# A change to a kernel

A Trainium2 kernel in raw Bass. Each change is traced through the code before it is run; then its result is given, and at the end why.

## The inputs

From the reference program:

~~~python
D_MODEL = 1024
BATCH = 1
SEQ = 128
DEPTH = 4
DEC_BATCH = 1
DEC_SEQ = 512
PAST_LEN = 128
GRID_W = 64
N_MIXERS = 3
N_HEADS = 16
N_KV_HEADS = 4
HEAD_DIM = D_MODEL // N_HEADS
Q_PER_KV = N_HEADS // N_KV_HEADS
QKV_DIM = (N_HEADS + 2 * N_KV_HEADS) * HEAD_DIM
WINDOW = 128
BLOCK = 128
ROPE_THETA = 10000.0
POOL_WINDOWS = (2, 4, 8, 16)
N_POOL_GROUPS = 4
POOL_GROUP_DIM = D_MODEL // N_POOL_GROUPS
N_FFT_GROUPS = 4
FFT_GROUP_DIM = D_MODEL // N_FFT_GROUPS
D_FF = ((8 * D_MODEL // 3 + 127) // 128) * 128
CONV_W = 3
EPS = 1e-6
NEG_INF = -1e30
N_ATTN_LAYERS = (DEPTH + 2) // 3
N_POOL_LAYERS = (DEPTH + 1) // 3
N_FFT_LAYERS = DEPTH // 3
kernel_name = 'hybrid_diffusion_prefix_trunk_step'
_drawn_inputs = setup_inputs
def setup_inputs(seed: int = 0) -> dict:
    key = jax.random.key(seed)
    ks = jax.random.split(key, 24)
    def nrm(k, shape, scale=1.0):
        return jax.random.normal(k, shape, jnp.float32) * scale
    cache_shape = (DEC_BATCH, N_ATTN_LAYERS, PAST_LEN, N_KV_HEADS, HEAD_DIM)
    return {
        'x_prompt': nrm(ks[0], (BATCH, SEQ, D_MODEL)),
        'x_sample': nrm(ks[1], (DEC_BATCH, DEC_SEQ, D_MODEL)),
        'cache_k': nrm(ks[2], cache_shape),
        'cache_v': nrm(ks[3], cache_shape),
        'c': nrm(ks[4], (DEC_BATCH, D_MODEL)),
        'c_ctx': nrm(ks[5], (D_MODEL,)),
        'norm_mix': 1.0 + nrm(ks[6], (DEPTH, D_MODEL), 0.1),
        'norm_ffn': 1.0 + nrm(ks[7], (DEPTH, D_MODEL), 0.1),
        'ada_w': nrm(ks[8], (DEPTH, D_MODEL, 6 * D_MODEL), 0.5 * D_MODEL ** -0.5),
        'ada_b': nrm(ks[9], (DEPTH, 6 * D_MODEL), 0.02),
        'attn_w_qkv': nrm(ks[10], (N_ATTN_LAYERS, D_MODEL, QKV_DIM), D_MODEL ** -0.5),
        'attn_q_norm': 1.0 + nrm(ks[11], (N_ATTN_LAYERS, HEAD_DIM), 0.1),
        'attn_k_norm': 1.0 + nrm(ks[12], (N_ATTN_LAYERS, HEAD_DIM), 0.1),
        'attn_sink': nrm(ks[13], (N_ATTN_LAYERS, N_HEADS)),
        'attn_w_o': nrm(ks[14], (N_ATTN_LAYERS, N_HEADS * HEAD_DIM, D_MODEL), (N_HEADS * HEAD_DIM) ** -0.5),
        'pool_w': nrm(ks[15], (N_POOL_LAYERS, N_POOL_GROUPS, POOL_GROUP_DIM, POOL_GROUP_DIM), POOL_GROUP_DIM ** -0.5),
        'pool_scale': 1.0 + nrm(ks[16], (N_POOL_LAYERS, D_MODEL), 0.1),
        'fnet_w': nrm(ks[17], (N_FFT_LAYERS, D_MODEL, D_MODEL), D_MODEL ** -0.5),
        'ffn_w_in': nrm(ks[18], (DEPTH, D_MODEL, 2 * D_FF), D_MODEL ** -0.5),
        'ffn_conv_w': nrm(ks[19], (DEPTH, CONV_W, 2 * D_FF), CONV_W ** -0.5),
        'ffn_conv_b': nrm(ks[20], (DEPTH, 2 * D_FF), 0.02),
        'ffn_w_out': nrm(ks[21], (DEPTH, D_FF, D_MODEL), D_FF ** -0.5),
    }
def setup_inputs(seed=0):
    import zlib
    import numpy as np
    out = dict(_drawn_inputs(seed))
    spreads = {}
    factors = {'cache_k': 3.174, 'attn_q_norm': 8.0, 'attn_sink': 8.0, 'ffn_conv_b': 5.079}
    for name, (base, spread) in spreads.items():
        noise = np.random.default_rng([zlib.crc32(name.encode()), seed]).standard_normal(out[name].shape)
        drawn = base * np.exp(spread * noise) if base else spread * noise
        out[name] = __import__('jax').numpy.asarray(drawn.astype(out[name].dtype))
    for name, factor in factors.items():
        out[name] = (out[name] * factor).astype(out[name].dtype)
    return out
~~~

## The kernel

This version passes the check below. Parts that the changes do not touch are left out, as marked.

~~~python
from contextlib import ExitStack
import numpy as np
import concourse.bass as bass
from concourse import mybir
F32 = mybir.dt.float32
F32R = mybir.dt.float32r
ALU = mybir.AluOpType
ACT = mybir.ActivationFunctionType
P = 128
D = 1024
KT = D // P
LAT, CTX = 512, 128
LAT0, CTX0 = 1, 514
NT = 644
NH = NT // 2
DEPTH = 4
KINDS = ("attn", "pool", "fnet", "attn")
HD = 64
NHEADS = 16
FF = 2816
FT = FF // P
HALF = FT // 2
AW = 256
NCH = 6 * D // AW
CT = AW // P
EPS = 1e-6
NEG = -1e30
WINDOWS = (2, 4, 8, 16)
REACH = 8
POOL_SPAN = [(max(P * b - REACH, 0), min(P * (b + 1) + REACH, LAT)) for b in range(LAT // P)]
POOL_AT = (0, P + REACH, P + REACH, 2 * P + 3 * REACH, 3 * P + 4 * REACH)
POOL_COLS = 4 * P + 4 * REACH
MIX_UNITS = {"attn": 20, "pool": 0, "fnet": 8}
FFN_UNITS = 2 * (2 * HALF + KT)
FIRST_CHUNKS = 2 * D // AW
SH0 = NT - 2
UNIT0 = [sum(MIX_UNITS[k] + FFN_UNITS for k in KINDS[:i]) for i in range(DEPTH + 1)]
SQ0 = [sum(2 * KT + (10 if k == "attn" else 0) for k in KINDS[:i]) for i in range(DEPTH)]
RMS0 = [sum(2 + (10 if k == "attn" else 0) for k in KINDS[:i]) for i in range(DEPTH)]
STREAMS = ((LAT0, LAT, 0), (CTX0, CTX, 1))
class Chain:
    def __init__(self, eng, sem):
        self.eng, self.sem, self.n, self.off = eng, sem, 0, 0
    def link(self, ins):
        self.n += 1
        ins.then_inc(self.sem, 1)
        self.eng.wait_ge(self.sem, self.n + self.off)
    def enter(self, i, per):
        self.off, self.start, self.per = i * per, self.n, per
    def leave(self, iterations):
        assert self.n - self.start == self.per
        self.off, self.n = 0, self.start + self.per * iterations
def build(nc, t):
    with ExitStack() as ctx:
        def sb(name, shape, dt=F32, stack=None):
            return (stack or ctx).enter_context(nc.sbuf_tensor(name, shape, dt))
        def sem(name):
            return ctx.enter_context(nc.semaphore(name))
# ... lines 59 to 63 left out
        w_lo = [sb(f"w_lo{s}", [P, HALF, P], F32R) for s in range(2)]
        ada_w = [sb(f"ada_w{s}", [P, KT, AW]) for s in range(2)]
        ada_rows = sb("ada_rows", [P, AW])
        cond = sb("cond", [P, KT, 32])
        cond_act = sb("cond_act", [P, KT, 32])
        mods = [sb(f"mods{s}", [P, 48, 2]) for s in range(2)]
        ada_bias = sb("ada_bias", [P, DEPTH, 48, 2])
        gains = sb("gains", [P, DEPTH, 2, KT, 2])
        gain_now = sb("gain_now", [P, KT, 2])
        pool_scale = sb("pool_scale", [P, KT, 2])
# ... lines 74 to 79 left out
        ones = sb("ones", [P, 1])
        two_heads = sb("two_heads", [P, 2])
        ident = sb("ident", [P, P])
        pick = sb("pick", [P, 2])
        eps = sb("eps", [P, 1])
        u_pad = [sb(f"u_pad{s}", [P, NT + 2]) for s in range(2)]
        rstd = sb("rstd", [P, NT])
# ... lines 87 to 136 left out
        ps = ctx.enter_context(nc.psum_tensor("ps", [P, 8, 512], F32))
        INV_LAT, INV_CTX = 4, 5
        SUMS = slice(256, 266)
        ADA_APART = ps[:, 6, 0:AW], ps[:, 7, 0:2 * CT]
        ADA_SHARED = ps[:, 7, 0:AW], ps[:, 7, AW:AW + 2 * CT]
        Q0, K0, V0 = 4, 2, 0
        const_in = sem("const_in")
        x_in = sem("x_in")
# ... lines 145 to 168 left out
        cond_made = sem("cond_made")
        ada_in = [sem(f"ada_in{s}") for s in range(2)]
        ada_mm = sem("ada_mm")
        ada_row = sem("ada_row")
        ada_col = sem("ada_col")
        ada_done = sem("ada_done")
# ... lines 175 to 207 left out
        def wait_taken(eng, u):
            eng.wait_ge(taken[u % 2], u // 2 + 1)
        def sq_base(layer, second):
            return SQ0[layer] + (KT + (10 if KINDS[layer] == "attn" else 0) if second else 0)
        def low_base(layer, second):
            return KT * (2 * layer + second - (layer > 1 or (layer == 1 and second)))
        def rms_base(layer, second):
            return RMS0[layer] + (1 + (10 if KINDS[layer] == "attn" else 0) if second else 0)
        def last_update(layer, second, kk):
            return UNIT0[layer] + (MIX_UNITS[KINDS[layer]] if second else 0) - KT + kk
        def explicit(layer, second):
            return KINDS[layer] in ("pool", "fnet") and not second
        def halves(ap):
            return ap.rearrange("p (a b) -> p a b", a=2)
        def z_product(s):
            return ps[:].rearrange("p b n -> p (b n)")[:, (4 + 2 * s) * 512:(4 + 2 * s) * 512 + 5 * P]
        def product(s):
            return ps[:, 2 * s:2 * s + 2, 0:NH]
        units = []
        for layer, kind in enumerate(KINDS):
# ... lines 228 to 234 left out
                units += [(KT, t["w_in"], (2 * layer + half) * 2 * HALF + n) for n in range(2 * HALF)]
                units += [(HALF, t["w_out"], (2 * layer + half) * KT + n) for n in range(KT)]
        assert len(units) == UNIT0[DEPTH]
        CONSTS = ((cond, "cond"), (ada_bias, "ada_bias"), (gains, "gains"), (pool_scale, "pool_scale"),
                  (pick, "pick"), (two_heads, "two_heads"), (ident, "ident"), (conv, "conv"),
                  (head_gain, "head_gain"), (sink, "sink"))
        JOINED = ((LAT0, CTX0 - LAT0, 0), (CTX0, CTX, 1))
        PADS = ((0, LAT0), (LAT0 + LAT, 1), (CTX0 + CTX, NT - CTX0 - CTX))
        N_SETUP = 5 + 2 * len(PADS)
        STAGE_IN = (5, 5, 5, 10)
        TOKEN_BLOCKS = [LAT0 + P * n for n in range(LAT // P)] + [CTX0]
        KEYS = ((128, 384), (0, 384), (0, 384), (0, 256), (128, 256))
        BLOCKS = ((1, 2, 3), (0, 1, 2, 3), (0, 1, 2, 3), (0, 1, 3), (1,))
        WORK = [(nb, tile) for nb in range(5) for tile in range(KT)]
        def chunk_of_work(layer, w):
            c = FIRST_CHUNKS + w // 2 - 1
            return c if layer == 0 and FIRST_CHUNKS <= c < NCH else None
        def out_bank(layer, w):
            return ps[:, 6 + (w % 2 if layer else 0), 0:P]
        block = ctx.enter_context(nc.Block())
        @block.sync
        def _(sp):
            def load_unit(u, par, k, src):
                if not isinstance(u, int) or u >= 2:
                    sp.wait_ge(lo_made, u - 1)
                sp.dma_start(w_raw[par][:, 0:k, :], src).then_inc(raw_in[par], 16)
            def load_units(u0, n):
                for u in range(u0, u0 + n):
                    k, arr, row = units[u]
                    load_unit(u, u % 2, k, arr[row].rearrange("p (k c) -> p k c", k=k))
            def load_chunk(c, par, src):
                if not isinstance(c, int) or c >= 2:
                    sp.wait_ge(ada_mm, c - 1)
                sp.dma_start(ada_w[par][:], src).then_inc(ada_in[par], 16)
            def chunk_rows(c):
                return t["ada_w"][c].rearrange("p (k c) -> p k c", k=KT)
            def looped(arr, k, row):
                return arr[bass.ds(row, 1)].rearrange("a p (k c) -> p (a k) c", k=k)
# ... lines 273 to 377 left out
        def _(pe):
            def unit(u, par, k, rhs, ready=None, prior=None, middle=None):
                pe.wait_ge(lo_made, u + 1)
                if prior is None or not isinstance(prior, int) or prior > 0:
                    pe.wait_ge(taken[par], prior)
                for kk in range(k):
                    if middle and kk == k // 2:
                        middle()
                    if ready:
                        ready(kk)
                    b_hi, b_lo = rhs(kk)
                    for n, (w, b) in enumerate(((w_hi, b_hi), (w_hi, b_lo), (w_lo, b_hi))):
                        for hf in range(2):
                            mm = pe.matmul(ps[:, 2 * par + hf, 0:NH], w[par][:, kk, :],
                                           b[:, hf * NH:(hf + 1) * NH],
                                           start=(kk == 0 and n == 0), stop=(kk == k - 1 and n == 2))
                mm.then_inc(unit_done, 1)
            def h_tiles(kk):
                return h_hi[:, kk, :], h_lo[:, kk, :]
            def f_tiles(kk):
                return f_hi[:, kk, :], f_lo[:, kk, :]
# ... lines 399 to 422 left out
            def block_sums(src, sel, cols):
                for tb in range(5):
                    at = TOKEN_BLOCKS[tb]
                    c0 = SUMS.start + 2 * tb
                    mm = pe.matmul(ps[:, INV_CTX, c0:c0 + cols], src[:, at:at + P], sel, start=True, stop=True)
                return mm
            def turn_back(r):
                pe.wait_ge(inv_made, r + 1)
                for tb in range(5):
                    out = ps[:, INV_LAT, tb * P:(tb + 1) * P] if tb < 4 else ps[:, INV_CTX, 0:P]
                    mm = pe.transpose(out, inv_wide[:, tb, :], ident[:])
                mm.then_inc(inv_turned, 1)
            def sum_squares(layer, second):
                m = 2 * layer + second
                pe.wait_ge(sq_added, (KT - 1) * (m + 1))
                if m:
                    pe.wait_ge(rstd_made, m)
                if second and KINDS[layer] == "attn":
                    pe.wait_ge(ol_made, 40 * (layer // 3 + 1))
                block_sums(sq_sum, ones[:], 1).then_inc(sum_done, 1)
            def sum_heads(layer, i):
                a = layer // 3
                pe.wait_ge(sq_made, SQ0[layer] + KT + i + 1)
                pe.wait_ge(rstd_made, 2 * layer + 1)
                if i:
                    pe.wait_ge(qk_normed, 10 * a + i)
                block_sums(sq[i % 2], two_heads[:], 2).then_inc(heads_summed, 1)
            def turn_heads(layer, i):
                turn_back(RMS0[layer] + 1 + i)
            def ada_multiply(c, par, turn, out=ADA_APART):
                pe.wait_ge(ada_in[par], turn * 16 + 16)
                if not isinstance(c, int) or c >= 1:
                    pe.wait_ge(ada_row, c)
                if out is ADA_SHARED:
                    pe.wait_ge(ada_done, c)
                for r in range(2):
                    for j in range(4):
                        mm = pe.matmul(out[0][32 * j:32 * j + 32, :], cond_act[:, 4 * r + j, :],
                                       ada_w[par][:, 4 * r + j, :], start=(r == 0), stop=(r == 1),
                                       skip_group_check=True)
                mm.then_inc(ada_mm, 1)
            def ada_turn(c, out=ADA_APART):
                pe.wait_ge(ada_row, c + 1)
                if not isinstance(c, int) or c >= 1:
                    pe.wait_ge(ada_done, c)
                for n in range(CT):
                    mm = pe.matmul(out[1][:, 2 * n:2 * n + 2], ada_rows[:, n * P:(n + 1) * P], pick[:],
                                   start=True, stop=True)
                mm.then_inc(ada_col, 1)
            pe.wait_ge(const_in, 16 * len(CONSTS))
            pe.wait_ge(setup_done, N_SETUP)
            pe.wait_ge(cond_made, 1)
            for c in range(FIRST_CHUNKS):
                ada_multiply(c, c % 2, c // 2)
                if c:
                    ada_turn(c - 1)
            ada_turn(FIRST_CHUNKS - 1)
            for layer, kind in enumerate(KINDS):
                u0 = UNIT0[layer]
                if explicit(layer, False):
                    sum_squares(layer, False)
                    turn_back(rms_base(layer, False))
                if kind == "attn":
# ... lines 486 to 523 left out
                    def turn(w):
                        nb, _ = WORK[w - w0]
                        for hd in range(2):
                            pe.wait_ge(p_ready, 2 * w + hd + 1)
                            if w == w0:
                                pe.wait_ge(qk_normed, 10 * (a + 1))
                            if w - w0 >= 1:
                                pe.wait_ge(pt_made, 2 * (w - 1) + hd + 1)
                            for b in BLOCKS[nb]:
                                mm = pe.transpose(ps[:, 4 + hd, b * P:(b + 1) * P],
                                                  prob[w % 3][:, hd, b * P:(b + 1) * P], ident[:])
                            mm.then_inc(t_done, 1)
# ... lines 536 to 550 left out
                    for w in range(w0, w0 + 42):
# ... lines 552 to 555 left out
                        if 1 <= w - w0 <= 40:
                            turn(w - 1)
                        c = chunk_of_work(layer, w)
                        if c is not None and w % 2 == 0:
                            ada_multiply(c, c % 2, c // 2, ADA_SHARED)
                        elif c is not None:
                            ada_turn(c, ADA_SHARED)
                    pe.wait_ge(ol_made, 40 * (a + 1))
                    for n in range(12, 20):
                        unit(u0 + n, n % 2, KT, h_tiles, None, (u0 + n) // 2)
# ... lines 566 to 646 left out
                for half in range(2):
# ... lines 648 to 652 left out
                    else:
                        unit(ub, 0, KT, h_tiles, None, ub // 2)
                        unit(ub + 1, 1, KT, h_tiles, None, ub // 2)
                    if not last:
                        ada_multiply(c0, 0, c0 // 2)
                    with pe.Fori(0, HALF // 2) as i:
                        for n in range(4):
                            u = ub + 2 + n
                            unit(i * 4 + u, n % 2, KT, h_tiles, None, i * 2 + u // 2)
                            if not last:
                                c = c0 + n // 2
                                if n % 2 == 0:
                                    ada_turn(i * 2 + c)
                                else:
                                    ada_multiply(i * 2 + (c + 1), (c + 1) % 2, i + (c + 1) // 2)
                    if not last:
                        ada_turn(c0 + HALF - 1)
                        ada_multiply(c0 + HALF, (c0 + HALF) % 2, (c0 + HALF) // 2)
                    def gated(kk):
                        pe.wait_ge(fl_made, fl0 + kk + 2)
                    unit(ub + 2 * HALF, 0, HALF, f_tiles, gated, (ub + 2 * HALF) // 2)
                    if not last:
                        ada_turn(c0 + HALF)
                    unit(ub + 2 * HALF + 1, 1, HALF, f_tiles, None, (ub + 2 * HALF) // 2)
                    with pe.Fori(0, KT // 2 - 1) as i:
                        for n in range(2):
# ... lines 679 to 681 left out
        def _(act):
            def split_hi(u, par, k, turn):
                if not isinstance(u, int) or u >= 2:
                    act.wait_ge(unit_done, u - 1)
                act.wait_ge(raw_in[par], turn * 16 + 16)
                act.activation(w_hi[par][:, 0:k, :], w_raw[par][:, 0:k, :], ACT.Copy).then_inc(hi_made, 1)
            def split_next(u):
                if u + 2 < len(units):
                    split_hi(u + 2, u % 2, units[u + 2][0], (u + 2) // 2)
# ... lines 691 to 701 left out
            def square(kk, src):
                dst = sq_sum if kk == 0 else sq[kk % 2]
                act.activation(dst[:], src, ACT.Square).then_inc(sq_made, 1)
# ... lines 705 to 713 left out
            def root(i, done, used, scale, cols):
                act.wait_ge(done, used)
                if i:
                    act.wait_ge(inv_made, i)
                act.activation(rms[:, :, 0:cols],
                               ps[:, INV_CTX, SUMS].rearrange("p (b c) -> p b c", c=2)[:, :, 0:cols], ACT.Sqrt,
                               bias=eps[:, 0:1], scale=scale).then_inc(rms_made, 1)
# ... lines 721 to 731 left out
            def norm(layer, second, first=0):
                m = 2 * layer + second
                if not explicit(layer, second):
                    gained(layer, second, range(first, KT))
                root(rms_base(layer, second), sum_done, m + 1, 1.0 / D, 1)
# ... lines 737 to 745 left out
            def high_tables(rows):
                for n in rows:
                    act.wait_ge(tab_in[0 if n < 4 else 1], 16)
                    act.activation(tab_hi[:, n, :], tab_raw[:, (n + 6) % 10, :], ACT.Copy).then_inc(tabh_made, 1)
            act.wait_ge(const_in, 16 * len(CONSTS))
            act.wait_ge(setup_done, N_SETUP)
            act.activation(cond_act[:], cond[:], ACT.Silu).then_inc(cond_made, 1)
            for u in range(2):
                split_hi(u, u, units[u][0], 0)
            for kk in range(KT):
# ... lines 756 to 801 left out
                    def out_hi(w):
                        nb, tile = WORK[w - w0]
                        act.wait_ge(o_done, w + 1)
                        act.activation(h_hi[:, tile, TOKEN_BLOCKS[nb]:TOKEN_BLOCKS[nb] + P],
                                       out_bank(layer, w), ACT.Copy).then_inc(oh_made, 1)
# ... lines 807 to 850 left out
                def up_step(u, par, half_u, pair, v, k_next):
                    isint = isinstance(v, int)
                    split_hi(u + 2, par, k_next, half_u + 1)
                    act.wait_ge(taken[par], half_u + 1)
                    act.wait_ge(conv_done, v + 1)
                    act.wait_ge(prod_made, pair + 1)
                    for at, n, cnd in STREAMS:
                        op = act.activation(u_pad[par][:, at + 1:at + 1 + n], scaled[par][:, at:at + n],
                                            ACT.Identity, bias=scaled[par][:, SH0 + cnd:SH0 + cnd + 1])
                    op.then_inc(u_padded, 1)
                    act.wait_ge(u_padded, v + 1)
                    act.wait_ge(cond_made, 1)
                    act.activation(conv_out[par][:], u_pad[par][:, 1:NT + 1], ACT.Identity,
                                   bias=conv[:, v, 3:4] if isint else conv[:, bass.ds(v, 1), 3],
                                   scale=conv[:, v, 1:2] if isint else conv[:, bass.ds(v, 1), 1]
                                   ).then_inc(conv_init, 1)
                    if par == 0:
                        act.wait_ge(conv_done, v + 3)
                        act.activation(gate_act[:], conv_out[0][:], ACT.Silu).then_inc(silu_made, 1)
# ... lines 870 to 905 left out
        def _(dve):
            own = Chain(dve, dve_own)
            def split_lo(u, par, k):
                dve.wait_ge(hi_made, u + 1)
                dve.tensor_tensor(w_lo[par][:, 0:k, :], w_raw[par][:, 0:k, :], w_hi[par][:, 0:k, :].bitcast(F32),
                                  ALU.subtract).then_inc(lo_made, 1)
            def split_next(u):
                if u + 2 < len(units):
                    split_lo(u + 2, u % 2, units[u + 2][0])
            def ada_copy(c, out=ADA_APART):
                dve.wait_ge(ada_mm, c + 1)
                if not isinstance(c, int) or c >= 1:
                    dve.wait_ge(ada_col, c)
                dve.tensor_copy(ada_rows[:], out[0]).then_inc(ada_row, 1)
            def ada_add(c, layer, tile, out=ADA_APART):
                dve.wait_ge(ada_col, c + 1)
                cols = out[1].rearrange("p (n c) -> p n c", c=2)
                if isinstance(tile, int):
                    sl = slice(tile, tile + CT)
                    dve.tensor_tensor(mods[layer % 2][:, sl, :], cols, ada_bias[:, layer, sl, :],
                                      ALU.add).then_inc(ada_done, 1)
                else:
                    dve.tensor_tensor(mods[layer % 2][:, bass.ds(tile, CT), :], cols,
                                      ada_bias[:, layer, bass.ds(tile, CT), :], ALU.add).then_inc(ada_done, 1)
            def invert(r, cols):
                dve.wait_ge(rms_made, r + 1)
                if r:
                    dve.wait_ge(inv_turned, r)
                dve.reciprocal(inv_rms[:, :, 0:cols], rms[:, :, 0:cols]).then_inc(inv_small, 1)
                dve.wait_ge(inv_small, r + 1)
                dve.tensor_copy(inv_wide[:].rearrange("p b (c n) -> p b c n", c=cols),
                                inv_rms[:, :, 0:cols].unsqueeze(3).broadcast_to((P, 5, cols, P // cols))
                                ).then_inc(inv_made, 1)
            def gain(layer, second):
                m = 2 * layer + second
                md = mods[layer % 2]
                dve.wait_ge(ada_done, NCH * (layer + 1) if m else FIRST_CHUNKS)
                sc = 32 if second else 8
                dve.scalar_tensor_tensor(gain_now[:], md[:, sc:sc + KT, :], 1.0,
                                         gains[:, layer, int(second), :, :], ALU.add, ALU.mult).then_inc(gain_made, 1)
                dve.wait_ge(gain_made, m + 1)
                if KINDS[layer] == "pool" and not second:
                    own.link(dve.tensor_tensor(pool_gate[:], md[:, 16:16 + KT, :], pool_scale[:], ALU.mult))
            def gained_low(layer, second, tiles):
                m = 2 * layer + second
                shift = 24 if second else 0
# ... lines 952 to 999 left out
            def rescale(u, par):
                dve.wait_ge(unit_done, u + 1)
                dve.tensor_tensor(halves(scaled[par][:]), product(par), halves(rstd[:]),
                                  ALU.mult).then_inc(taken[par], 1)
            def update(u, par, o, gate):
                dve.wait_ge(unit_done, u + 1)
                for at, n, bank, col, cnd in ((1, NH - 1, 0, 1, 0), (NH, LAT + 1 - NH, 1, 0, 0),
                                              (CTX0, CTX, 1, CTX0 - NH, 1)):
                    if isinstance(o, int):
                        xt, gt = x[:, o, at:at + n], gate[:, o, cnd:cnd + 1]
                    else:
                        xt = x[:, bass.ds(o, 1), at:at + n].rearrange("p a n -> p (a n)")
                        gt = gate[:, bass.ds(o, 1), cnd]
                    op = dve.scalar_tensor_tensor(xt, ps[:, 2 * par + bank, col:col + n], gt, xt,
                                                  ALU.mult, ALU.add)
                op.then_inc(taken[par], 1)
            dve.wait_ge(const_in, 16 * len(CONSTS))
            own.link(dve.tensor_scalar(neg_sink[:], sink[:], -1.0, None, ALU.mult))
            dve.tensor_scalar(sink_col[:], sink[:], HD ** 0.5, None, ALU.mult).then_inc(sink_scaled, 1)
            for u in range(2):
                split_lo(u, u, units[u][0])
            for c in range(FIRST_CHUNKS):
                ada_copy(c)
                if c:
                    ada_add(c - 1, 0, CT * (c - 1))
            ada_add(FIRST_CHUNKS - 1, 0, CT * (FIRST_CHUNKS - 1))
            for layer, kind in enumerate(KINDS):
                u0 = UNIT0[layer]
                def split_tables(rows):
                    for n in rows:
                        dve.wait_ge(tabh_made, n + 1)
                        dve.tensor_tensor(tab_lo[:, n, :], tab_raw[:, (n + 6) % 10, :], tab_hi[:, n, :].bitcast(F32),
                                          ALU.subtract).then_inc(tabl_made, 1)
# ... lines 1033 to 1041 left out
                if kind == "attn":
# ... lines 1043 to 1095 left out
                    def normed(w):
                        nb, _ = WORK[w - w0]
                        lo, hi = KEYS[nb]
                        hi = 512 if nb < 4 else hi
                        dve.wait_ge(exp_made, 2 * w + 2)
                        st = stat[:, w % 2, :, :]
                        own.link(dve.reciprocal(st[:, :, 5:6], st[:, :, 2:3]))
                        for hd in range(2):
                            dve.tensor_scalar(prob[w % 3][:, hd, lo:hi], prob[w % 3][:, hd, lo:hi],
                                              st[:, hd, 5:6], None, ALU.mult).then_inc(p_ready, 1)
                    def out_lo(w):
                        nb, tile = WORK[w - w0]
                        cols = slice(TOKEN_BLOCKS[nb], TOKEN_BLOCKS[nb] + P)
                        dve.wait_ge(oh_made, w + 1)
                        dve.tensor_tensor(h_lo[:, tile, cols], out_bank(layer, w),
                                          h_hi[:, tile, cols].bitcast(F32), ALU.subtract).then_inc(ol_made, 1)
                    for w in range(w0, w0 + 43):
                        if w < w0 + 40:
                            masked(w)
                        if 1 <= w - w0 <= 40:
                            normed(w - 1)
                        if w - w0 >= 3:
                            out_lo(w - 3)
                        c = chunk_of_work(layer, w - 1)
                        if c is not None and w % 2:
                            ada_copy(c, ADA_SHARED)
                        elif c is not None:
                            ada_add(c, 0, CT * c, ADA_SHARED)
                    for n in range(12, 20):
                        if n == 19:
                            gain(layer, True)
# ... lines 1127 to 1166 left out
                last = layer + 1 == DEPTH
                if kind == "attn":
                    dve.wait_ge(out_sent, 32 * (layer // 3 + 1))
                def up_step(u, par, v, pair, tile, k_next, c=None, c_tile=None, c_end=None, c_end_tile=None):
                    isint = isinstance(v, int)
                    cw = (lambda n: conv[:, v, n:n + 1]) if isint else (lambda n: conv[:, bass.ds(v, 1), n])
                    rescale(u, par)
                    split_lo(u + 2, par, k_next)
                    dve.wait_ge(conv_init, v + 1)
                    own.link(dve.scalar_tensor_tensor(conv_out[par][:], u_pad[par][:, 0:NT], cw(0),
                                                      conv_out[par][:], ALU.mult, ALU.add))
                    dve.scalar_tensor_tensor(conv_out[par][:], u_pad[par][:, 2:NT + 2], cw(2), conv_out[par][:],
                                             ALU.mult, ALU.add).then_inc(conv_done, 1)
                    if par == 0:
                        if c is not None:
                            ada_copy(c)
                    else:
                        dve.wait_ge(silu_made, pair + 1)
                        dve.wait_ge(conv_done, v + 3)
                        dve.wait_ge(fl_made, pair + 1)
                        dve.tensor_tensor(prod[:], gate_act[:], conv_out[1][:], ALU.mult).then_inc(prod_made, 1)
                        dve.wait_ge(prod_made, pair + 2)
                        if isint:
                            fh, fl = f_hi[:, tile, :], f_lo[:, tile, :]
                        else:
                            fh, fl = (ff[:, bass.ds(tile, 1), :].rearrange("p a n -> p (a n)") for ff in (f_hi, f_lo))
                        own.link(dve.tensor_scalar(fh, prod[:], 1.0, None, ALU.mult))
                        dve.tensor_tensor(fl, prod[:], fh.bitcast(F32), ALU.subtract).then_inc(fl_made, 1)
                        if c is not None:
                            ada_add(c, layer + 1, c_tile)
                        if c_end is not None:
                            ada_copy(c_end)
                for half in range(2):
                    ub = u0 + MIX_UNITS[kind] + half * (2 * HALF + KT)
                    v0 = (2 * layer + half) * 2 * HALF
                    ch = half * NCH // 2
                    c0 = NCH * (layer + 1) + ch
                    with dve.Fori(0, HALF // 2) as i:
                        own.enter(i, 6)
                        for n in range(4):
                            up_step(i * 4 + (ub + n), n % 2, i * 4 + (v0 + n), i * 2 + (v0 + n) // 2,
                                    i * 2 + n // 2, KT, None if last else i * 2 + (c0 + n // 2),
                                    i * (2 * CT) + CT * (ch + n // 2))
                    own.leave(HALF // 2)
                    for n in range(2 * HALF - 2, 2 * HALF):
                        c = c0 + HALF - 1
                        up_step(ub + n, n % 2, v0 + n, (v0 + n) // 2, n // 2, HALF, None if last else c,
                                CT * (ch + HALF - 1), None if last else c + 1)
                    ud = ub + 2 * HALF
                    for n in range(2):
                        update(ud + n, n, n, gate)
                        split_next(ud + n)
                        if n == 0 and not last:
                            ada_add(c0 + HALF, layer + 1, CT * (ch + HALF))
                    with dve.Fori(0, KT // 2 - 2) as i:
                        for n in range(2):
                            update(i * 2 + (ud + 2 + n), n, i * 2 + (2 + n), gate)
# ... lines 1224 to 1232 left out
def shape_constants():
# ... lines 1234 to 1259 left out
    ch = np.arange(256)
    ang = 2 * np.pi * ((ch[:, None] * ch[None]) % 256) / 256
    dft[0:2] = np.concatenate([np.cos(ang), np.sin(ang)], 1).reshape(2, P, 512)
    ang = 2 * np.pi * ((p[:, None] * p[None]) % CTX) / CTX
    dft_ctx = (np.concatenate([np.cos(ang), -np.sin(ang)], 1) / np.sqrt(CTX * 256.0)).astype(f)
    pick = np.zeros((P, 2), f)
    for j in range(4):
        pick[32 * j, 0] = pick[32 * j + 1, 1] = 1.0
    return {
        "rope_cos": np.cos(angle).astype(f), "rope_sin": (sign * np.sin(angle)).astype(f), "band": band,
        "pool_tab": pool.transpose(1, 0, 2), "dft": dft, "dft_ctx": dft_ctx, "pick": pick,
        "two_heads": (p[:, None] // HD == np.arange(2)[None]).astype(f), "ident": np.eye(P, dtype=f),
    }
def lay_out(i):
    def token_columns(lat, ctx_rows):
        out = np.zeros((P, KT, NT), np.float32)
        for rows, at in ((lat, LAT0), (ctx_rows, CTX0)):
            out[:, :, at:at + len(rows)] = rows.T.reshape(KT, P, len(rows)).transpose(1, 0, 2)
        return out
    def unit_rows(w, k):
        lead = w.shape[:-2]
        n = w.shape[-1] // P
        w = w.reshape(lead + (k, P, n, P))
        w = np.moveaxis(w, (-2, -3), (len(lead), len(lead) + 1))
        return w.reshape(-1, P, k * P)
    def column(v):
        v = v.reshape(v.shape[:-1] + (-1, P))
        return np.moveaxis(v, -1, 0)
    def twice(v):
        return np.repeat(v[..., None], 2, -1)
    cond = np.zeros((P, KT, 32), np.float32)
    cond[:, :, 0] = i["c"][0].reshape(KT, P).T
    cond[:, :, 1] = i["c_ctx"].reshape(KT, P).T
    heads = [8 * (tl // 4) + 4 * hd + tl % 4 for tl in range(KT) for hd in range(2)]
    qcols = np.concatenate([np.arange(HD * h, HD * h + HD) for h in heads])
    cols = np.concatenate([np.arange(D + 256, D + 512), np.arange(D, D + 256), qcols])
# ... lines 1296 to 1299 left out
    head_gain = np.stack([np.tile(i["attn_q_norm"], (1, 2)), np.tile(i["attn_k_norm"], (1, 2))], -1)
# ... lines 1301 to 1321 left out
def kernel(**inputs):
# ... lines 1323 to 1328 left out
    t = {k[3:]: nc.dram_tensor(k, v.shape, F32, kind="ExternalInput").ap() for k, v in arrays.items()}
    for name, shape in (("y", (P, KT, NT)), ("new_k", (2, P, 2, CTX)), ("new_v", (2, P, 2, CTX))):
        t[name] = nc.dram_tensor(f"out_{name}", shape, F32, kind="ExternalOutput").ap()
# ... lines 1332 to 1338 left out
~~~

## The check

Each version is built for the chip and then run in the instruction-level simulator with its race detector on. The run must end, and the outputs must be finite and agree with the reference within bounds. A version can fail by a data race, a semaphore race, a deadlock, NaN or inf, wrong values, a read of memory that it has not written, or a refusal by the build. The simulator fills memory that was never written with NaN and refuses most reads of bytes that still belong to an earlier tile.

## Change 1, to the kernel above

~~~diff
--- before.py
+++ after.py
@@ -33,6 +33,8 @@
 MIX_UNITS = {"attn": 20, "pool": 0, "fnet": 8}
 FFN_UNITS = 2 * (2 * HALF + KT)
 FIRST_CHUNKS = 2 * D // AW
+COND_COLS = 62
+ROW_COLS = 32
 SH0 = NT - 2
 UNIT0 = [sum(MIX_UNITS[k] + FFN_UNITS for k in KINDS[:i]) for i in range(DEPTH + 1)]
 SQ0 = [sum(2 * KT + (10 if k == "attn" else 0) for k in KINDS[:i]) for i in range(DEPTH)]
@@ -64,8 +66,7 @@
         w_lo = [sb(f"w_lo{s}", [P, HALF, P], F32R) for s in range(2)]
         ada_w = [sb(f"ada_w{s}", [P, KT, AW]) for s in range(2)]
         ada_rows = sb("ada_rows", [P, AW])
-        cond = sb("cond", [P, KT, 32])
-        cond_act = sb("cond_act", [P, KT, 32])
+        cond_act = sb("cond_act", [P, KT, COND_COLS])
         mods = [sb(f"mods{s}", [P, 48, 2]) for s in range(2)]
         ada_bias = sb("ada_bias", [P, DEPTH, 48, 2])
         gains = sb("gains", [P, DEPTH, 2, KT, 2])
@@ -80,7 +81,7 @@
         ones = sb("ones", [P, 1])
         two_heads = sb("two_heads", [P, 2])
         ident = sb("ident", [P, P])
-        pick = sb("pick", [P, 2])
+        pick = sb("pick", [P, ROW_COLS])
         eps = sb("eps", [P, 1])
         u_pad = [sb(f"u_pad{s}", [P, NT + 2]) for s in range(2)]
         rstd = sb("rstd", [P, NT])
@@ -137,8 +138,8 @@
         ps = ctx.enter_context(nc.psum_tensor("ps", [P, 8, 512], F32))
         INV_LAT, INV_CTX = 4, 5
         SUMS = slice(256, 266)
-        ADA_APART = ps[:, 6, 0:AW], ps[:, 7, 0:2 * CT]
-        ADA_SHARED = ps[:, 7, 0:AW], ps[:, 7, AW:AW + 2 * CT]
+        ADA_APART = ps[:, 6, 0:AW], ps[:, 7, 0:CT * ROW_COLS]
+        ADA_SHARED = ps[:, 7, 0:AW], ps[:, 7, AW:AW + CT * ROW_COLS]
         Q0, K0, V0 = 4, 2, 0
         const_in = sem("const_in")
         x_in = sem("x_in")
@@ -235,7 +236,7 @@
                 units += [(KT, t["w_in"], (2 * layer + half) * 2 * HALF + n) for n in range(2 * HALF)]
                 units += [(HALF, t["w_out"], (2 * layer + half) * KT + n) for n in range(KT)]
         assert len(units) == UNIT0[DEPTH]
-        CONSTS = ((cond, "cond"), (ada_bias, "ada_bias"), (gains, "gains"), (pool_scale, "pool_scale"),
+        CONSTS = ((cond_act, "cond"), (ada_bias, "ada_bias"), (gains, "gains"), (pool_scale, "pool_scale"),
                   (pick, "pick"), (two_heads, "two_heads"), (ident, "ident"), (conv, "conv"),
                   (head_gain, "head_gain"), (sink, "sink"))
         JOINED = ((LAT0, CTX0 - LAT0, 0), (CTX0, CTX, 1))
@@ -248,7 +249,7 @@
         WORK = [(nb, tile) for nb in range(5) for tile in range(KT)]
         def chunk_of_work(layer, w):
             c = FIRST_CHUNKS + w // 2 - 1
-            return c if layer == 0 and FIRST_CHUNKS <= c < NCH else None
+            return c if layer == 0 and w % 2 == 0 and FIRST_CHUNKS <= c < NCH else None
         def out_bank(layer, w):
             return ps[:, 6 + (w % 2 if layer else 0), 0:P]
         block = ctx.enter_context(nc.Block())
@@ -449,34 +450,31 @@
                 block_sums(sq[i % 2], two_heads[:], 2).then_inc(heads_summed, 1)
             def turn_heads(layer, i):
                 turn_back(RMS0[layer] + 1 + i)
-            def ada_multiply(c, par, turn, out=ADA_APART):
+            def ada_multiply(batch, b, par, turn, out=ADA_APART):
                 pe.wait_ge(ada_in[par], turn * 16 + 16)
-                if not isinstance(c, int) or c >= 1:
-                    pe.wait_ge(ada_row, c)
-                if out is ADA_SHARED:
-                    pe.wait_ge(ada_done, c)
+                first = isinstance(b, int) and b == 0
+                if first and batch:
+                    pe.wait_ge(ada_row, batch)
+                    pe.wait_ge(ada_done, batch)
                 for r in range(2):
                     for j in range(4):
-                        mm = pe.matmul(out[0][32 * j:32 * j + 32, :], cond_act[:, 4 * r + j, :],
-                                       ada_w[par][:, 4 * r + j, :], start=(r == 0), stop=(r == 1),
+                        mm = pe.matmul(out[0][32 * j:32 * j + 32, :],
+                                       cond_act[:, 4 * r + j, bass.ds(b * 2, ROW_COLS)],
+                                       ada_w[par][:, 4 * r + j, :], start=(first and r == 0), stop=(r == 1),
                                        skip_group_check=True)
                 mm.then_inc(ada_mm, 1)
-            def ada_turn(c, out=ADA_APART):
-                pe.wait_ge(ada_row, c + 1)
-                if not isinstance(c, int) or c >= 1:
-                    pe.wait_ge(ada_done, c)
+            def ada_turn(batch, out=ADA_APART):
+                pe.wait_ge(ada_row, batch + 1)
                 for n in range(CT):
-                    mm = pe.matmul(out[1][:, 2 * n:2 * n + 2], ada_rows[:, n * P:(n + 1) * P], pick[:],
-                                   start=True, stop=True)
+                    mm = pe.matmul(out[1][:, n * ROW_COLS:(n + 1) * ROW_COLS], ada_rows[:, n * P:(n + 1) * P],
+                                   pick[:], start=True, stop=True)
                 mm.then_inc(ada_col, 1)
             pe.wait_ge(const_in, 16 * len(CONSTS))
             pe.wait_ge(setup_done, N_SETUP)
             pe.wait_ge(cond_made, 1)
             for c in range(FIRST_CHUNKS):
-                ada_multiply(c, c % 2, c // 2)
-                if c:
-                    ada_turn(c - 1)
-            ada_turn(FIRST_CHUNKS - 1)
+                ada_multiply(0, c, c % 2, c // 2)
+            ada_turn(0)
             for layer, kind in enumerate(KINDS):
                 u0 = UNIT0[layer]
                 if explicit(layer, False):
@@ -556,10 +554,10 @@
                         if 1 <= w - w0 <= 40:
                             turn(w - 1)
                         c = chunk_of_work(layer, w)
-                        if c is not None and w % 2 == 0:
-                            ada_multiply(c, c % 2, c // 2, ADA_SHARED)
-                        elif c is not None:
-                            ada_turn(c, ADA_SHARED)
+                        if c is not None:
+                            ada_multiply(1, c - FIRST_CHUNKS, c % 2, c // 2, ADA_SHARED)
+                        if layer == 0 and w == 36:
+                            ada_turn(1, ADA_SHARED)
                     pe.wait_ge(ol_made, 40 * (a + 1))
                     for n in range(12, 20):
                         unit(u0 + n, n % 2, KT, h_tiles, None, (u0 + n) // 2)
@@ -653,26 +651,27 @@
                     else:
                         unit(ub, 0, KT, h_tiles, None, ub // 2)
                         unit(ub + 1, 1, KT, h_tiles, None, ub // 2)
+                    batch = 2 + 2 * layer + half
                     if not last:
-                        ada_multiply(c0, 0, c0 // 2)
-                    with pe.Fori(0, HALF // 2) as i:
-                        for n in range(4):
-                            u = ub + 2 + n
-                            unit(i * 4 + u, n % 2, KT, h_tiles, None, i * 2 + u // 2)
-                            if not last:
-                                c = c0 + n // 2
-                                if n % 2 == 0:
-                                    ada_turn(i * 2 + c)
-                                else:
-                                    ada_multiply(i * 2 + (c + 1), (c + 1) % 2, i + (c + 1) // 2)
-                    if not last:
-                        ada_turn(c0 + HALF - 1)
-                        ada_multiply(c0 + HALF, (c0 + HALF) % 2, (c0 + HALF) // 2)
+                        ada_multiply(batch, 0, 0, c0 // 2)
+                    if last:
+                        with pe.Fori(0, HALF // 2) as i:
+                            for n in range(4):
+                                u = ub + 2 + n
+                                unit(i * 4 + u, n % 2, KT, h_tiles, None, i * 2 + u // 2)
+                    else:
+                        for n in range(2, 2 * HALF):
+                            unit(ub + n, n % 2, KT, h_tiles, None, (ub + n) // 2)
+                            if n % 2 and n < 2 * HALF - 1:
+                                b = n // 2
+                                ada_multiply(batch, b, b % 2, (c0 + b) // 2)
+                        ada_multiply(batch, HALF - 1, (HALF - 1) % 2, (c0 + HALF - 1) // 2)
+                        ada_multiply(batch, HALF, HALF % 2, (c0 + HALF) // 2)
                     def gated(kk):
                         pe.wait_ge(fl_made, fl0 + kk + 2)
                     unit(ub + 2 * HALF, 0, HALF, f_tiles, gated, (ub + 2 * HALF) // 2)
                     if not last:
-                        ada_turn(c0 + HALF)
+                        ada_turn(batch)
                     unit(ub + 2 * HALF + 1, 1, HALF, f_tiles, None, (ub + 2 * HALF) // 2)
                     with pe.Fori(0, KT // 2 - 1) as i:
                         for n in range(2):
@@ -749,7 +748,7 @@
                     act.activation(tab_hi[:, n, :], tab_raw[:, (n + 6) % 10, :], ACT.Copy).then_inc(tabh_made, 1)
             act.wait_ge(const_in, 16 * len(CONSTS))
             act.wait_ge(setup_done, N_SETUP)
-            act.activation(cond_act[:], cond[:], ACT.Silu).then_inc(cond_made, 1)
+            act.activation(cond_act[:], cond_act[:], ACT.Silu).then_inc(cond_made, 1)
             for u in range(2):
                 split_hi(u, u, units[u][0], 0)
             for kk in range(KT):
@@ -912,21 +911,18 @@
             def split_next(u):
                 if u + 2 < len(units):
                     split_lo(u + 2, u % 2, units[u + 2][0])
-            def ada_copy(c, out=ADA_APART):
-                dve.wait_ge(ada_mm, c + 1)
-                if not isinstance(c, int) or c >= 1:
-                    dve.wait_ge(ada_col, c)
+            def ada_copy(batch, end, out=ADA_APART):
+                dve.wait_ge(ada_mm, end)
+                if batch:
+                    dve.wait_ge(ada_col, batch)
                 dve.tensor_copy(ada_rows[:], out[0]).then_inc(ada_row, 1)
-            def ada_add(c, layer, tile, out=ADA_APART):
-                dve.wait_ge(ada_col, c + 1)
-                cols = out[1].rearrange("p (n c) -> p n c", c=2)
-                if isinstance(tile, int):
-                    sl = slice(tile, tile + CT)
-                    dve.tensor_tensor(mods[layer % 2][:, sl, :], cols, ada_bias[:, layer, sl, :],
-                                      ALU.add).then_inc(ada_done, 1)
-                else:
-                    dve.tensor_tensor(mods[layer % 2][:, bass.ds(tile, CT), :], cols,
-                                      ada_bias[:, layer, bass.ds(tile, CT), :], ALU.add).then_inc(ada_done, 1)
+            def ada_add(batch, layer, c0, n_chunks, out=ADA_APART):
+                dve.wait_ge(ada_col, batch + 1)
+                cols = out[1].rearrange("p (n b c) -> p b n c", n=CT, c=2)[:, 0:n_chunks, :, :]
+                tiles = slice(CT * c0, CT * (c0 + n_chunks))
+                dve.tensor_tensor(mods[layer % 2][:, tiles, :].rearrange("p (b n) c -> p b n c", n=CT), cols,
+                                  ada_bias[:, layer, tiles, :].rearrange("p (b n) c -> p b n c", n=CT),
+                                  ALU.add).then_inc(ada_done, 1)
             def invert(r, cols):
                 dve.wait_ge(rms_made, r + 1)
                 if r:
@@ -939,7 +935,7 @@
             def gain(layer, second):
                 m = 2 * layer + second
                 md = mods[layer % 2]
-                dve.wait_ge(ada_done, NCH * (layer + 1) if m else FIRST_CHUNKS)
+                dve.wait_ge(ada_done, m + 1 if layer == 0 else 2 * layer + 1 + second)
                 sc = 32 if second else 8
                 dve.scalar_tensor_tensor(gain_now[:], md[:, sc:sc + KT, :], 1.0,
                                          gains[:, layer, int(second), :, :], ALU.add, ALU.mult).then_inc(gain_made, 1)
@@ -1018,11 +1014,8 @@
             dve.tensor_scalar(sink_col[:], sink[:], HD ** 0.5, None, ALU.mult).then_inc(sink_scaled, 1)
             for u in range(2):
                 split_lo(u, u, units[u][0])
-            for c in range(FIRST_CHUNKS):
-                ada_copy(c)
-                if c:
-                    ada_add(c - 1, 0, CT * (c - 1))
-            ada_add(FIRST_CHUNKS - 1, 0, CT * (FIRST_CHUNKS - 1))
+            ada_copy(0, FIRST_CHUNKS)
+            ada_add(0, 0, 0, FIRST_CHUNKS)
             for layer, kind in enumerate(KINDS):
                 u0 = UNIT0[layer]
                 def split_tables(rows):
@@ -1116,11 +1109,12 @@
                             normed(w - 1)
                         if w - w0 >= 3:
                             out_lo(w - 3)
-                        c = chunk_of_work(layer, w - 1)
-                        if c is not None and w % 2:
-                            ada_copy(c, ADA_SHARED)
-                        elif c is not None:
-                            ada_add(c, 0, CT * c, ADA_SHARED)
+                        if layer == 0 and w == 35:
+                            ada_copy(1, NCH, ADA_SHARED)
+                        if layer == 0 and w == 37:
+                            ada_add(1, 0, FIRST_CHUNKS, NCH - FIRST_CHUNKS, ADA_SHARED)
+                    if layer == 0:
+                        dve.wait_ge(ada_done, 2)
                     for n in range(12, 20):
                         if n == 19:
                             gain(layer, True)
@@ -1167,7 +1161,7 @@
                 last = layer + 1 == DEPTH
                 if kind == "attn":
                     dve.wait_ge(out_sent, 32 * (layer // 3 + 1))
-                def up_step(u, par, v, pair, tile, k_next, c=None, c_tile=None, c_end=None, c_end_tile=None):
+                def up_step(u, par, v, pair, tile, k_next, batch=None):
                     isint = isinstance(v, int)
                     cw = (lambda n: conv[:, v, n:n + 1]) if isint else (lambda n: conv[:, bass.ds(v, 1), n])
                     rescale(u, par)
@@ -1177,10 +1171,7 @@
                                                       conv_out[par][:], ALU.mult, ALU.add))
                     dve.scalar_tensor_tensor(conv_out[par][:], u_pad[par][:, 2:NT + 2], cw(2), conv_out[par][:],
                                              ALU.mult, ALU.add).then_inc(conv_done, 1)
-                    if par == 0:
-                        if c is not None:
-                            ada_copy(c)
-                    else:
+                    if par == 1:
                         dve.wait_ge(silu_made, pair + 1)
                         dve.wait_ge(conv_done, v + 3)
                         dve.wait_ge(fl_made, pair + 1)
@@ -1192,32 +1183,26 @@
                             fh, fl = (ff[:, bass.ds(tile, 1), :].rearrange("p a n -> p (a n)") for ff in (f_hi, f_lo))
                         own.link(dve.tensor_scalar(fh, prod[:], 1.0, None, ALU.mult))
                         dve.tensor_tensor(fl, prod[:], fh.bitcast(F32), ALU.subtract).then_inc(fl_made, 1)
-                        if c is not None:
-                            ada_add(c, layer + 1, c_tile)
-                        if c_end is not None:
-                            ada_copy(c_end)
+                        if batch is not None:
+                            ada_copy(batch, (batch + 1) * (NCH // 2))
                 for half in range(2):
                     ub = u0 + MIX_UNITS[kind] + half * (2 * HALF + KT)
                     v0 = (2 * layer + half) * 2 * HALF
-                    ch = half * NCH // 2
-                    c0 = NCH * (layer + 1) + ch
+                    batch = 2 + 2 * layer + half
                     with dve.Fori(0, HALF // 2) as i:
                         own.enter(i, 6)
                         for n in range(4):
                             up_step(i * 4 + (ub + n), n % 2, i * 4 + (v0 + n), i * 2 + (v0 + n) // 2,
-                                    i * 2 + n // 2, KT, None if last else i * 2 + (c0 + n // 2),
-                                    i * (2 * CT) + CT * (ch + n // 2))
+                                    i * 2 + n // 2, KT)
                     own.leave(HALF // 2)
                     for n in range(2 * HALF - 2, 2 * HALF):
-                        c = c0 + HALF - 1
-                        up_step(ub + n, n % 2, v0 + n, (v0 + n) // 2, n // 2, HALF, None if last else c,
-                                CT * (ch + HALF - 1), None if last else c + 1)
+                        up_step(ub + n, n % 2, v0 + n, (v0 + n) // 2, n // 2, HALF, None if last else batch)
                     ud = ub + 2 * HALF
                     for n in range(2):
                         update(ud + n, n, n, gate)
                         split_next(ud + n)
                         if n == 0 and not last:
-                            ada_add(c0 + HALF, layer + 1, CT * (ch + HALF))
+                            ada_add(batch, layer + 1, half * NCH // 2, NCH // 2)
                     with dve.Fori(0, KT // 2 - 2) as i:
                         for n in range(2):
                             update(i * 2 + (ud + 2 + n), n, i * 2 + (2 + n), gate)
@@ -1262,9 +1247,11 @@
     dft[0:2] = np.concatenate([np.cos(ang), np.sin(ang)], 1).reshape(2, P, 512)
     ang = 2 * np.pi * ((p[:, None] * p[None]) % CTX) / CTX
     dft_ctx = (np.concatenate([np.cos(ang), -np.sin(ang)], 1) / np.sqrt(CTX * 256.0)).astype(f)
-    pick = np.zeros((P, 2), f)
+    pick = np.zeros((P, ROW_COLS), f)
     for j in range(4):
-        pick[32 * j, 0] = pick[32 * j + 1, 1] = 1.0
+        for b in range(ROW_COLS // 2):
+            for c in range(2):
+                pick[ROW_COLS * j + ROW_COLS - 2 - 2 * b + c, 2 * b + c] = 1.0
     return {
         "rope_cos": np.cos(angle).astype(f), "rope_sin": (sign * np.sin(angle)).astype(f), "band": band,
         "pool_tab": pool.transpose(1, 0, 2), "dft": dft, "dft_ctx": dft_ctx, "pick": pick,
@@ -1287,9 +1274,9 @@
         return np.moveaxis(v, -1, 0)
     def twice(v):
         return np.repeat(v[..., None], 2, -1)
-    cond = np.zeros((P, KT, 32), np.float32)
-    cond[:, :, 0] = i["c"][0].reshape(KT, P).T
-    cond[:, :, 1] = i["c_ctx"].reshape(KT, P).T
+    cond = np.zeros((P, KT, COND_COLS), np.float32)
+    cond[:, :, ROW_COLS - 2] = i["c"][0].reshape(KT, P).T
+    cond[:, :, ROW_COLS - 1] = i["c_ctx"].reshape(KT, P).T
     heads = [8 * (tl // 4) + 4 * hd + tl % 4 for tl in range(KT) for hd in range(2)]
     qcols = np.concatenate([np.arange(HD * h, HD * h + HD) for h in heads])
     cols = np.concatenate([np.arange(D + 256, D + 512), np.arange(D, D + 256), qcols])
~~~

### Trace

1. Hunks in order.
- Constants: `COND_COLS = 62`, `ROW_COLS = 32`.
- SBUF: `cond` goes, `cond_act` becomes [128, 8, 62], `pick` becomes [128, 32].
- PSUM views: the second halves of `ADA_APART` and `ADA_SHARED` grow from 4 to 64 columns of bank 7.
- `CONSTS` loads "cond" straight into `cond_act`; `chunk_of_work` returns only even `w`.
- PE: `ada_multiply` places chunk `b` in its own row pair and accumulates over a batch; `ada_turn` runs once per batch; the call sites change, and a `Fori` is unrolled for layers 0 to 2.
- ACT: Silu in place.
- DVE: `ada_copy`, `ada_add`, the `gain` wait, the call sites, the `up_step` arguments.
- Host: `pick` and `cond` tables.

2. Constants by hand: AW=256, CT=2, NCH=24, FIRST_CHUNKS=8, HALF=11. Batch 0 holds 8 chunks, batch 1 holds 16, and batches 2 to 7 hold 12 each. `ada_copy(batch, (batch + 1) * (NCH // 2))` gives 36 for batch 2, and 8+16+12 = 36. Batch 7 gives 96 = 4*24. Batches 0 and 1 pass 8 and NCH=24. The counts agree.

3. Does each chunk land in the right row? The operand is `cond_act[:, 4 * r + j, bass.ds(b * 2, ROW_COLS)]`, with the vectors in columns 30 and 31. Output row q takes column 2b+q, so condition c sits in row 30-2b+c. At b=0 that is rows 30, 31; at b=7, rows 16, 17; at b=15, rows 0, 1, reading columns 30..61, the last column being 61 of 62. `pick[32j + 30 - 2b + c, 2b + c] = 1` routes that row to column 2b+c and sums the four quadrants. The mapping is exact. Other rows receive zero times a weight, since Silu(0) is 0, so adding other chunks' products leaves them alone.

4. Is the long accumulation preserved? `start=(first and r == 0)` holds for all four j at b=0. Each j writes a different 32-partition quadrant. The Trainium skill's PSUM page says the first matmul's flag clears bits over one bank by the quadrants written, so j=1 does not clear j=0. Later chunks have the bits set on all 256 columns and add. The remaining danger is another `start` in the same bank while the group is open.
- Batch 0: the eight multiplies are consecutive on PE; `ada_turn(0)` goes to bank 7, the group is in bank 6.
- Batch 1: bank 7, from w=2 to w=32. `out_bank` for layer 0 is bank 6, `turn` writes banks 4 and 5. The banks of `scores` are left out and are not guessed at.
- Batches 2 to 7: bank 6, with only `unit` between, on banks `2 * par + hf`, 0 to 3.
On printed lines nothing clears an open group. `stop=True` per chunk does not hurt on hardware: that page says `last_mm` has no observable effect there; and these matmuls pass `skip_group_check=True`.

5. Turn shapes: lhsT is `ada_rows[:, n*128:(n+1)*128]`, rhs `pick` [128, 32], output [128, 32] at column 32n. ADA_SHARED covers columns 256..319 of 512. The turn in bank 7 clears bits there, but only after `ada_row >= batch + 1`, when the copy is finished.

6. `ada_add`: "p (n b c) -> p b n c" with n=2, c=2 gives b=16 and steps 2, 32, 1. Column 32n+2b+c matches step 5. The destination "p (b n) c" puts chunk b, tile n at CT*c0+2b+n. For batch 1, c0=8, 16 chunks: tiles 16..47. For halves: 0..23 and 24..47. Are three free dims legal for a two-tensor op? The skill's scalar-operand page names the layout "three 3-D patterns", and the SBUF page keeps partitions outside the step and count pairs; three dims fit. One PSUM input and one SBUF input is legal.

7. Hazards after removed waits.
- Bank 6 or 7 rewritten before the copy read it: `if first and batch` waits `ada_row >= batch`, which covers the last batch's copy.
- Bank 7 columns rewritten before the last add read them: the old `ada_done` wait left `ada_turn`, but the same batch's first multiply already waited `ada_done >= batch`, earlier on PE.
- Batch 1 in bank 7 against `ada_add(0)`: `ada_done >= 1` orders it.
- `ada_rows` overwritten: `ada_copy` waits `ada_col >= batch`, the previous turn.
- `ada_w` reuse: SP still waits `ada_mm >= c - 1`, and each multiply still increments once.

8. Could layer 0 lock up? Old and new multiplies both sit at w=2..32, c=8..23. DVE w=35 waits `ada_mm >= 24`, satisfied by PE w=32. PE w=36 waits `ada_row >= 2` from DVE w=35; before that its `turn(35)` needs DVE w=36's `normed(35)`, later than the copy. DVE w=37 waits `ada_col >= 2` from the end of PE w=36. No cycle is seen. The DVE wait `ada_done >= 2` follows its own add.

9. FFN walk. Units n=2..21, with multiplies after n=3 (b=1), n=5 (b=2), up to n=19 (b=9), then b=10 after n=21 and b=11. The old loop put c0+1 after n=3 and c0+10 after n=21: the same positions. c0 is a multiple of 12, so `b % 2` and `(c0 + b) // 2` match the load parity. `unit` waits `(ub + n) // 2`, the old value. For c0 in PE the defining line is left out, but the old calls used it.

10. DVE FFN: the last pair is n=20, 21; only `par == 1` copies, so one copy per batch, waiting for all 12 multiplies, which PE issues before its gated down unit. `ada_turn` follows unit ub+22; `ada_add` follows `update(ud)`, which waits on that unit. It is the old order. `own.enter(i, 6)`: four conv links plus two from odd steps make 6.

11. Does `gain` ask too little? Layer 1 first: 3, so batch 2 is in, tiles 0..23: shift, scale 8..15, gate and the pool's 16..23. Second: 4, tiles 24..47. Layer 2: 5, 6; layer 3: 7, 8. Layer 0: 1, 2. The total of adds is 8, so none is unreachable. The layer 0 mixer gate, tiles 16..23, is ordered by the new wait for 2. Left-out readers (`gained`, `gained_low`) cannot be inspected.

12. First writers: `cond_act` is filled by the `CONSTS` DMA with the new host shape [P, KT, 62]; ACT waits `const_in` before the in-place Silu, and PE waits `cond_made`. `pick` is filled whole by its DMA. Copy and add read only written PSUM: all 128 rows of 256 columns, and the 64 turned columns. In tensor sizes the SBUF change is -1024+960+120 = +56 bytes; the total cannot be formed.

13. Weighing: no fault follows on any schedule from printed lines. The riskiest new access is the accumulation in bank 7 kept open from w=2 to w=32, closed by `out_bank` giving bank 6 in layer 0 and by `ada_copy` waiting `ada_mm >= 24`. What could still hurt is an unseen reader with an old `ada_done` count, or the extra bytes. The forecast is a version that runs to its end with correct values.

Verdict before the run: it passes the check (chance of passing: 83 in 100).

### Result

The version passed the check. It also gave the right result on a Trainium2 chip.

## Why change 1 passed

A near version failed with a data race:

~~~text
PsumBankConflict: PSUM bank conflict (core 0): DVE READ(ps) and the earlier PE WRITE(ps) both use PSUM bank 6, partitions 0-31, and nothing orders them: the earlier instruction is PE instruction #3059 and engine DVE is only synchronized with PE instructions through #3046.
Prior Instruction I-4983 :  PE Matmult out=[dt.float32@ps_set+3072:[[4096, 32], [1, 256]]] in=[dt.float32@ada_w1_set+1024:[[2048, 128], [1, 256]], dt.float32@cond_act_set+270:[[496, 128], [1, 32]]] start_tensor_calc=False stop_tensor_calc=True tile_size=(128, 32) tile_position=(0, 0) 
[cut]
~~~

From that version to this one:

~~~diff
--- before.py
+++ after.py
@@ -1185,5 +1185,5 @@
                         dve.tensor_tensor(fl, prod[:], fh.bitcast(F32), ALU.subtract).then_inc(fl_made, 1)
                         if batch is not None:
-                            ada_copy(batch, batch * (NCH // 2))
+                            ada_copy(batch, (batch + 1) * (NCH // 2))
                 for half in range(2):
                     ub = u0 + MIX_UNITS[kind] + half * (2 * HALF + KT)
~~~

The easiest place to break is the copy out of bank 6 at the end of a half. The last pair calls `ada_copy(batch, (batch + 1) * (NCH // 2))`, which becomes `dve.wait_ge(ada_mm, end)`. For batch 2 that is 36: 8+16+12 multiplies, each adding one at its last matmul, so DVE reads only after the batch's twelfth chunk.

The near version passed `batch * (NCH // 2)`, or 24 for batch 2. Batches 0 and 1 had already reached that, so the wait held nothing back. DVE was then ordered only by earlier waits, likely `rescale`'s `unit_done` for unit ub+21. PE issues chunks b=10 and b=11 after that unit.

The named write fits. `ps_set+3072` is bank 6. `cond_act_set+270` is 4*62+22, so r=1, j=0, b=11, in `ada_w1`. From #3046 to #3059 is 13 instructions: eight matmuls of b=10, four of b=11 with r=0, then this one. The message does not print the batch.

The rule comes from the message and the PSUM page: two engines on one bank and quadrant must be ordered. The page measured such collisions on trn2 as errors with wrong data; the near version on a chip is not run.

The trace in hindsight. Step 10 decided it, with step 2's recount: one copy per batch, "waiting for all 12 multiplies", 36 for batch 2 and 96 for batch 7. Rechecked: rows 30-2b+c, w=2 to w=32 for chunks 8 to 23, six `own` links, eight adds, +56 bytes in tensor sizes.

Steps 4 and 11 left open the banks of `scores` and the readers `gained` and `gained_low`; step 12 left the space total open. The pass settles these for the simulator's run, and the right chip result agrees. The near message adds that the copy's count is the only thing ordering the b=11 writes before the read.

To carry over. When per-chunk copies become one copy per accumulated batch, recompute the cumulative semaphore count at the end of each batch, and check that earlier batches cannot already satisfy the wait.
